# Order of the TensorE stages inside one software-pipelined step of stick-breaking attention in the gated block

A Trainium2 kernel in raw Bass, reviewed for correctness before it was run.

## The reference

~~~python
import jax, jax.numpy as jnp
from jax import lax
import numpy as np
import math
D_MODEL = 1024
BATCH = 1
SEQ = 512
DEPTH = 2
CHUNK = 64
Q_BLOCK = 128
N_MIXERS = 2
EPS = 1e-6
A_HEADS = 8
A_LAT = 128
IDX_HEADS = 8
IDX_DIM = 64
TOPK_MAX = 256
A_Q_COLS = A_HEADS * A_LAT
A_IN_COLS = A_Q_COLS + A_LAT + IDX_HEADS * IDX_DIM + IDX_DIM + IDX_HEADS
B_HEADS = D_MODEL // 256
B_DK = D_MODEL // B_HEADS
B_DV = 2 * B_DK
B_IN_COLS = 2 * D_MODEL + 2 * (B_HEADS * B_DV)
ROPE_BASE = 10000.0
D_FF = 2816
CONV_W = 3
N_A = (DEPTH + N_MIXERS - 1) // N_MIXERS
N_B = DEPTH // N_MIXERS
def rms_norm(x, g):
    xf = x.astype(jnp.float32)
    y = xf * lax.rsqrt(jnp.mean(xf * xf, axis=-1, keepdims=True) + EPS)
    return (y * g.astype(jnp.float32)).astype(x.dtype)
def dsa_mixer(h, w_in, q_g, k_g, iq_g, ik_g, w_out):
    bsz, seq, _ = h.shape
    topk = min(TOPK_MAX, seq // 4)
    proj = h @ w_in
    o1 = A_Q_COLS
    o2 = o1 + A_LAT
    o3 = o2 + IDX_HEADS * IDX_DIM
    o4 = o3 + IDX_DIM
    q = proj[..., :o1].reshape(bsz, seq, A_HEADS, A_LAT)
    c = proj[..., o1:o2]
    qi = proj[..., o2:o3].reshape(bsz, seq, IDX_HEADS, IDX_DIM)
    ki = rms_norm(proj[..., o3:o4], ik_g)
    wi = proj[..., o4:] * (IDX_HEADS ** -0.5 * IDX_DIM ** -0.5)
    q = rms_norm(q, q_g) * (A_LAT ** -0.5)
    k = rms_norm(c, k_g)
    qi = rms_norm(qi, iq_g)
    nb = seq // Q_BLOCK
    def to_blocks(a):
        return a.reshape(bsz, nb, Q_BLOCK, *a.shape[2:]).swapaxes(0, 1)
    t_blk = jnp.arange(seq, dtype=jnp.int32).reshape(nb, Q_BLOCK)
    key_pos = jnp.arange(seq, dtype=jnp.int32)
    gather = jax.vmap(lambda a, idx: a[idx])
    def block(args):
        qb, qib, wb, tb = args
        limit = (tb // CHUNK + 1) * CHUNK
        admissible = key_pos[None, :] < limit[:, None]
        rel = jax.nn.relu(jnp.einsum('bqhd,bsd->bqhs', qib, ki).astype(jnp.float32))
        score = jnp.einsum('bqhs,bqh->bqs', rel, wb.astype(jnp.float32))
        score = jnp.where(admissible[None], score, -jnp.inf)
        _, idx = lax.top_k(score, topk)
        valid = idx < limit[None, :, None]
        k_sel = gather(k, idx)
        v_sel = gather(c, idx)
        logits = jnp.einsum('bqhd,bqkd->bqhk', qb, k_sel).astype(jnp.float32)
        logits = jnp.where(valid[:, :, None, :], logits, -jnp.inf)
        p = jax.nn.softmax(logits, axis=-1).astype(v_sel.dtype)
        return jnp.einsum('bqhk,bqkd->bqhd', p, v_sel)
    o = lax.map(block, (to_blocks(q), to_blocks(qi), to_blocks(wi), t_blk))
    o = o.swapaxes(0, 1).reshape(bsz, seq, A_Q_COLS)
    return o @ w_out
def rotary(x):
    seq, d = x.shape[1], x.shape[-1]
    inv = 1.0 / (ROPE_BASE ** (jnp.arange(0, d, 2, dtype=jnp.float32) / d))
    ang = jnp.arange(seq, dtype=jnp.float32)[:, None] * inv[None, :]
    cos = jnp.cos(ang)[None, :, None, :]
    sin = jnp.sin(ang)[None, :, None, :]
    xf = x.astype(jnp.float32)
    x1, x2 = xf[..., : d // 2], xf[..., d // 2:]
    return jnp.concatenate([x1 * cos - x2 * sin, x1 * sin + x2 * cos], axis=-1)
def retention_mixer(h, w_in, out_g, w_out):
    bsz, seq, _ = h.shape
    nc = seq // CHUNK
    proj = h @ w_in
    dq = B_HEADS * B_DK
    dv = B_HEADS * B_DV
    q = rotary(proj[..., :dq].reshape(bsz, seq, B_HEADS, B_DK))
    k = rotary(proj[..., dq:2 * dq].reshape(bsz, seq, B_HEADS, B_DK)) * (B_DK ** -0.5)
    v = proj[..., 2 * dq:2 * dq + dv].reshape(bsz, seq, B_HEADS, B_DV).astype(jnp.float32)
    g = proj[..., 2 * dq + dv:]
    log_gamma = jnp.log1p(-(2.0 ** (-5.0 - jnp.arange(B_HEADS, dtype=jnp.float32))))
    pos = jnp.arange(CHUNK, dtype=jnp.float32)
    diff = pos[:, None] - pos[None, :]
    decay_intra = jnp.where(diff[None] >= 0,
                            jnp.exp(jnp.maximum(diff, 0.0)[None] * log_gamma[:, None, None]), 0.0)
    xi = jnp.exp((pos + 1.0)[:, None] * log_gamma[None, :])
    zeta = jnp.exp((CHUNK - 1.0 - pos)[:, None] * log_gamma[None, :])
    gamma_c = jnp.exp(CHUNK * log_gamma)
    qc = q.reshape(bsz, nc, CHUNK, B_HEADS, B_DK)
    kc = k.reshape(bsz, nc, CHUNK, B_HEADS, B_DK)
    vc = v.reshape(bsz, nc, CHUNK, B_HEADS, B_DV)
    s = jnp.einsum('bnqhd,bnkhd->bnhqk', qc, kc) * decay_intra[None, None]
    intra = jnp.einsum('bnhqk,bnkhe->bnqhe', s, vc)
    def step(state, inp):
        qn, kn, vn = inp
        cross = jnp.einsum('bqhd,bhde->bqhe', qn, state) * xi[None, :, :, None]
        state = state * gamma_c[None, :, None, None] + jnp.einsum(
            'bkhd,bkhe->bhde', kn * zeta[None, :, :, None], vn)
        return state, cross
    state0 = jnp.zeros((bsz, B_HEADS, B_DK, B_DV), jnp.float32)
    _, cross = lax.scan(step, state0, (qc.swapaxes(0, 1), kc.swapaxes(0, 1), vc.swapaxes(0, 1)))
    ret = (intra + cross.swapaxes(0, 1)).reshape(bsz, seq, B_HEADS, B_DV)
    ret = rms_norm(ret, out_g.reshape(B_HEADS, B_DV)).reshape(bsz, seq, dv)
    y = ret * jax.nn.silu(g.astype(jnp.float32))
    return y.astype(h.dtype) @ w_out
def conv_ffn(h, w_up, conv_w, conv_b, w_down):
    seq = h.shape[1]
    u = h @ w_up
    up = jnp.pad(u, ((0, 0), (CONV_W - 1, 0), (0, 0)))
    u = sum(up[:, j:j + seq] * conv_w[j] for j in range(CONV_W)) + conv_b
    a, b = u[..., :D_FF], u[..., D_FF:]
    return (jax.nn.silu(a) * b) @ w_down
def first_inputs(seed: int = 0) -> dict:
    key = jax.random.key(seed)
    ks = jax.random.split(key, 16)
    def nrm(k, shape, scale):
        return jax.random.normal(k, shape, jnp.float32) * scale
    return {
        'x': nrm(ks[0], (BATCH, SEQ, D_MODEL), 1.0),
        'norm_mix_g': 1.0 + nrm(ks[1], (DEPTH, D_MODEL), 0.02),
        'norm_ffn_g': 1.0 + nrm(ks[2], (DEPTH, D_MODEL), 0.02),
        'a_w_in': nrm(ks[3], (N_A, D_MODEL, A_IN_COLS), D_MODEL ** -0.5),
        'a_q_g': 1.0 + nrm(ks[4], (N_A, A_LAT), 0.02),
        'a_k_g': 1.0 + nrm(ks[5], (N_A, A_LAT), 0.02),
        'a_iq_g': 1.0 + nrm(ks[6], (N_A, IDX_DIM), 0.02),
        'a_ik_g': 1.0 + nrm(ks[7], (N_A, IDX_DIM), 0.02),
        'a_w_out': nrm(ks[8], (N_A, A_Q_COLS, D_MODEL), A_Q_COLS ** -0.5),
        'b_w_in': nrm(ks[9], (N_B, D_MODEL, B_IN_COLS), D_MODEL ** -0.5),
        'b_out_g': 1.0 + nrm(ks[10], (N_B, B_HEADS * B_DV), 0.02),
        'b_w_out': nrm(ks[11], (N_B, B_HEADS * B_DV, D_MODEL), (B_HEADS * B_DV) ** -0.5),
        'f_w_up': nrm(ks[12], (DEPTH, D_MODEL, 2 * D_FF), D_MODEL ** -0.5),
        'f_conv_w': nrm(ks[13], (DEPTH, CONV_W, 2 * D_FF), CONV_W ** -0.5),
        'f_conv_b': nrm(ks[14], (DEPTH, 2 * D_FF), 0.01),
        'f_w_down': nrm(ks[15], (DEPTH, D_FF, D_MODEL), D_FF ** -0.5),
    }
def first_block(x, norm_mix_g, norm_ffn_g, a_w_in, a_q_g, a_k_g, a_iq_g, a_ik_g, a_w_out,
              b_w_in, b_out_g, b_w_out, f_w_up, f_conv_w, f_conv_b, f_w_down):
    for i in range(DEPTH):
        h = rms_norm(x, norm_mix_g[i])
        j = i // N_MIXERS
        if i % N_MIXERS == 0:
            x = x + dsa_mixer(h, a_w_in[j], a_q_g[j], a_k_g[j], a_iq_g[j], a_ik_g[j], a_w_out[j])
        else:
            x = x + retention_mixer(h, b_w_in[j], b_out_g[j], b_w_out[j])
        x = x + conv_ffn(rms_norm(x, norm_ffn_g[i]), f_w_up[i], f_conv_w[i], f_conv_b[i], f_w_down[i])
    return x
DEPTH_2 = 1
SG_WIDTH = 512
SG_GROUPS = 8
SG_GROUP_DIM = SG_WIDTH // SG_GROUPS
CHUNK_2 = 128
CV_WIDTH = 512
CV_KERNEL = 31
SB_HEADS = 8
SB_HEAD_DIM = 64
SB_WIDTH = SB_HEADS * SB_HEAD_DIM
N_BRANCH = 3
FFN_KERNEL = 3
IN_COLS = 2 * SG_WIDTH + 2 * CV_WIDTH + 3 * SB_WIDTH + N_BRANCH * D_MODEL
def rms_norm_2(x, g):
    xf = x.astype(jnp.float32)
    y = xf * lax.rsqrt(jnp.mean(xf * xf, axis=-1, keepdims=True) + EPS)
    return (y * g.astype(jnp.float32)).astype(x.dtype)
def layer_norm(x, g, b):
    xf = x.astype(jnp.float32)
    mu = jnp.mean(xf, axis=-1, keepdims=True)
    xc = xf - mu
    y = xc * lax.rsqrt(jnp.mean(xc * xc, axis=-1, keepdims=True) + EPS)
    return (y * g.astype(jnp.float32) + b.astype(jnp.float32)).astype(x.dtype)
def causal_depthwise_conv(x, w, b):
    k_width, ch = w.shape
    y = lax.conv_general_dilated(
        x, w[:, None, :].astype(x.dtype), window_strides=(1,), padding=[(k_width - 1, 0)],
        dimension_numbers=("NWC", "WIO", "NWC"), feature_group_count=ch)
    return y + b.astype(x.dtype)
def chunked_spatial_gating(v, w_s, b_s):
    bsz, t, _ = v.shape
    vc = v.reshape(bsz, t // CHUNK_2, CHUNK_2, SG_GROUPS, SG_GROUP_DIM)
    tril = jnp.tril(jnp.ones((CHUNK_2, CHUNK_2), dtype=bool))
    w_m = jnp.where(tril[None], w_s, jnp.zeros_like(w_s)).astype(v.dtype)
    out = jnp.einsum("gts,bcsgd->bctgd", w_m, vc) + b_s.T.astype(v.dtype)[:, :, None]
    return out.reshape(bsz, t, SG_WIDTH)
def stick_breaking_attention(q, k, v):
    bsz, t, h, dh = q.shape
    q = q.transpose(0, 2, 1, 3)
    k = k.transpose(0, 2, 1, 3)
    v = v.transpose(0, 2, 1, 3)
    scale = 1.0 / math.sqrt(dh)
    outs = []
    for i in range(t // Q_BLOCK):
        ctx = (i + 1) * Q_BLOCK
        q_blk = q[:, :, i * Q_BLOCK:ctx]
        z = jnp.einsum("bhqd,bhkd->bhqk", q_blk, k[:, :, :ctx]).astype(jnp.float32) * scale
        q_pos = i * Q_BLOCK + jnp.arange(Q_BLOCK)
        k_pos = jnp.arange(ctx)
        mask = k_pos[None, :] < q_pos[:, None]
        log_1m_beta = jnp.where(mask, jax.nn.log_sigmoid(-z), 0.0)
        cs = lax.cumsum(log_1m_beta, axis=3)
        log_a = jax.nn.log_sigmoid(z) + (cs[..., -1:] - cs)
        a = jnp.where(mask, jnp.exp(log_a), 0.0)
        outs.append(jnp.einsum("bhqk,bhkd->bhqd", a.astype(v.dtype), v[:, :, :ctx]))
    o = jnp.concatenate(outs, axis=2)
    return o.transpose(0, 2, 1, 3).reshape(bsz, t, h * dh)
def second_inputs(seed: int = 0) -> dict:
    key = jax.random.key(seed)
    ks = jax.random.split(key, 24)
    f32 = jnp.float32
    L, D = DEPTH_2, D_MODEL
    def nrm(k, shape, scale):
        return jax.random.normal(k, shape, f32) * scale
    return {
        "x": jax.random.normal(ks[0], (BATCH, SEQ, D), f32),
        "ln1_g": 1.0 + nrm(ks[1], (L, D), 0.05),
        "w_in": nrm(ks[2], (L, D, IN_COLS), D ** -0.5),
        "b_gate": nrm(ks[3], (L, N_BRANCH, D), 0.1),
        "sg_ln_g": 1.0 + nrm(ks[4], (L, SG_WIDTH), 0.05),
        "sg_ln_b": nrm(ks[5], (L, SG_WIDTH), 0.05),
        "sg_w": nrm(ks[6], (L, SG_GROUPS, CHUNK_2, CHUNK_2), CHUNK_2 ** -0.5),
        "sg_b": 1.0 + nrm(ks[7], (L, SG_GROUPS, CHUNK_2), 0.1),
        "w_a_out": nrm(ks[8], (L, SG_WIDTH, D), SG_WIDTH ** -0.5),
        "cv_w": nrm(ks[9], (L, CV_KERNEL, CV_WIDTH), CV_KERNEL ** -0.5),
        "cv_b": nrm(ks[10], (L, CV_WIDTH), 0.05),
        "cv_ln_g": 1.0 + nrm(ks[11], (L, CV_WIDTH), 0.05),
        "cv_ln_b": nrm(ks[12], (L, CV_WIDTH), 0.05),
        "w_b_out": nrm(ks[13], (L, CV_WIDTH, D), CV_WIDTH ** -0.5),
        "q_norm_g": 1.0 + nrm(ks[14], (L, SB_HEAD_DIM), 0.05),
        "k_norm_g": 1.0 + nrm(ks[15], (L, SB_HEAD_DIM), 0.05),
        "w_c_out": nrm(ks[16], (L, SB_WIDTH, D), SB_WIDTH ** -0.5),
        "w_out": nrm(ks[17], (L, D, D), D ** -0.5),
        "ln2_g": 1.0 + nrm(ks[18], (L, D), 0.05),
        "w_up": nrm(ks[19], (L, D, 2 * D_FF), D ** -0.5),
        "ffn_conv_w": nrm(ks[20], (L, FFN_KERNEL, 2 * D_FF), FFN_KERNEL ** -0.5),
        "ffn_conv_b": nrm(ks[21], (L, 2 * D_FF), 0.05),
        "w_down": nrm(ks[22], (L, D_FF, D), D_FF ** -0.5),
    }
def second_block(x, ln1_g, w_in, b_gate, sg_ln_g, sg_ln_b, sg_w, sg_b, w_a_out,
              cv_w, cv_b, cv_ln_g, cv_ln_b, w_b_out, q_norm_g, k_norm_g, w_c_out,
              w_out, ln2_g, w_up, ffn_conv_w, ffn_conv_b, w_down):
    bsz, t, d = x.shape
    split_at = np.cumsum([2 * SG_WIDTH, 2 * CV_WIDTH, 3 * SB_WIDTH]).tolist()
    for l in range(DEPTH_2):
        h = rms_norm_2(x, ln1_g[l])
        z = h @ w_in[l]
        z_a, z_b, z_c, z_g = jnp.split(z, split_at, axis=-1)
        a = jax.nn.gelu(z_a)
        u, v = jnp.split(a, 2, axis=-1)
        v = layer_norm(v, sg_ln_g[l], sg_ln_b[l])
        y_a = (u * chunked_spatial_gating(v, sg_w[l], sg_b[l])) @ w_a_out[l]
        p, g_lin = jnp.split(z_b, 2, axis=-1)
        c = p * jax.nn.sigmoid(g_lin)
        c = causal_depthwise_conv(c, cv_w[l], cv_b[l])
        c = jax.nn.silu(layer_norm(c, cv_ln_g[l], cv_ln_b[l]))
        y_b = c @ w_b_out[l]
        q, k, vv = jnp.split(z_c, 3, axis=-1)
        q = rms_norm_2(q.reshape(bsz, t, SB_HEADS, SB_HEAD_DIM), q_norm_g[l])
        k = rms_norm_2(k.reshape(bsz, t, SB_HEADS, SB_HEAD_DIM), k_norm_g[l])
        vv = vv.reshape(bsz, t, SB_HEADS, SB_HEAD_DIM)
        y_c = stick_breaking_attention(q, k, vv) @ w_c_out[l]
        gates = jax.nn.sigmoid(z_g.reshape(bsz, t, N_BRANCH, d) + b_gate[l].astype(z_g.dtype))
        merged = gates[:, :, 0] * y_a + gates[:, :, 1] * y_b + gates[:, :, 2] * y_c
        x = x + merged @ w_out[l]
        h2 = rms_norm_2(x, ln2_g[l])
        up = causal_depthwise_conv(h2 @ w_up[l], ffn_conv_w[l], ffn_conv_b[l])
        gate, val = jnp.split(up, 2, axis=-1)
        x = x + (jax.nn.silu(gate) * val) @ w_down[l]
    return x
def setup_inputs(seed=0):
    out = dict(first_inputs(seed))
    for name, value in second_inputs(seed + 1).items():
        if name != "x":
            out[name + "_2"] = value
    return out
def reference(
    x, norm_mix_g, norm_ffn_g, a_w_in, a_q_g, a_k_g, a_iq_g, a_ik_g, a_w_out, b_w_in, b_out_g,
    b_w_out, f_w_up, f_conv_w, f_conv_b, f_w_down, ln1_g_2, w_in_2, b_gate_2, sg_ln_g_2,
    sg_ln_b_2, sg_w_2, sg_b_2, w_a_out_2, cv_w_2, cv_b_2, cv_ln_g_2, cv_ln_b_2, w_b_out_2,
    q_norm_g_2, k_norm_g_2, w_c_out_2, w_out_2, ln2_g_2, w_up_2, ffn_conv_w_2, ffn_conv_b_2,
    w_down_2,
):
    x = first_block(
        x, norm_mix_g, norm_ffn_g, a_w_in, a_q_g, a_k_g, a_iq_g, a_ik_g, a_w_out, b_w_in,
        b_out_g, b_w_out, f_w_up, f_conv_w, f_conv_b, f_w_down,
    )
    return second_block(
        x, ln1_g_2, w_in_2, b_gate_2, sg_ln_g_2, sg_ln_b_2, sg_w_2, sg_b_2, w_a_out_2, cv_w_2,
        cv_b_2, cv_ln_g_2, cv_ln_b_2, w_b_out_2, q_norm_g_2, k_norm_g_2, w_c_out_2, w_out_2,
        ln2_g_2, w_up_2, ffn_conv_w_2, ffn_conv_b_2, w_down_2,
    )
_drawn_inputs = setup_inputs
def setup_inputs(seed=0):
    import zlib
    import numpy as np
    out = dict(_drawn_inputs(seed))
    spreads = {}
    factors = {'a_q_g': 8.0,
     'a_k_g': 8.0,
     'b_out_g': 5.248,
     'f_conv_b': 4.351,
     'b_gate_2': 3.345,
     'sg_ln_g_2': 19.452,
     'sg_ln_b_2': 19.006,
     'cv_ln_g_2': 11.814,
     'cv_ln_b_2': 15.373,
     'q_norm_g_2': 61.638,
     'k_norm_g_2': 69.303,
     'sg_b_2': 6.705,
     'ln2_g_2': 5.458,
     'ffn_conv_b_2': 5.713}
    for name, (base, spread) in spreads.items():
        noise = np.random.default_rng([zlib.crc32(name.encode()), seed]).standard_normal(out[name].shape)
        drawn = base * np.exp(spread * noise) if base else spread * noise
        out[name] = __import__('jax').numpy.asarray(drawn.astype(out[name].dtype))
    for name, factor in factors.items():
        out[name] = (out[name] * factor).astype(out[name].dtype)
    return out
~~~

## The kernel before

This version passed the check below.

Parts that the change does not touch are left out, as marked.

~~~python
from contextlib import ExitStack
import numpy as np
from itertools import chain
import concourse.bass as bass
from concourse import mybir
F = mybir.dt.float32
R = mybir.dt.float32r
I = mybir.dt.int32
ALU = mybir.AluOpType
ACT = mybir.ActivationFunctionType
AX = mybir.AxisListType
T = 512
EPS = 1e-6
NEG = -1e30
GONE = -3e38
FT = 22
FFN_GROUPS = [(0, 8), (8, 16), (16, 22)]
RING = 3
STAGE = 2
LEAD = 2
NXW = 1024
def weight_units():
# ... lines 23 to 72 left out
PARAMS = [("nm0", 8), ("nf0", 8), ("nm1", 8), ("nf1", 8), ("ln1", 8), ("ln2", 8), ("aq", 1), ("ak", 1),
          ("aiq", 1), ("aik", 1), ("bog", 16), ("cvw", 124), ("cvb", 4), ("cvg", 4), ("cvlb", 4),
          ("bgate", 24), ("qn", 1), ("kn", 1)]
PCOL = {}
# ... lines 77 to 80 left out
NPAR = _c
FPN = 4 * 2 * FT
C_ID, C_ADM, C_STRICT, C_Z, C_H, C_ONE = 0, 128, 256, 384, 384 + 21, 384 + 21 + 30
NCON = C_ONE + 1
# ... lines 85 to 110 left out
STATS = ["bst", "ast", "r1", "r0", "r3", "r2", "cn", "cst"]
IQ_STATS = ["iq0", "iq1", "iq2", "iq3", "ik"]
class Plan:
# ... lines 114 to 184 left out
    def ahead(self, key, early=False):
        return self.index[key] + 1 + (RING if early else LEAD)
def bank(P, e, key, hold=False):
    b = P.free[0] if P.longest_free else min(P.free, key=lambda x: (x - P.turn) % 8)
    P.free.remove(b)
# ... lines 190 to 246 left out
def feature(P, e, key, rows, of=None, off=0, ready=None, hold=False):
    o = bank(P, e, key, hold)
    wh, wl = unit(P, e, of or key, ("feat", key))
    for n, (rh, rl) in enumerate(rows):
# ... lines 251 to 255 left out
def tokens(P, e, name, units):
    for u, key in enumerate(units):
        wh, wl = unit(P, e, key, ("tok", (name, u, 3)))
        for j in range(4):
            o = bank(P, e, (name, j), True) if u == 0 else P.ps((name, j))
            c = slice(128 * j, 128 * j + 128)
            for kk in range(2):
# ... lines 263 to 270 left out
    for j in range(4):
        drop(P, (name, j))
def stat_mm(P, e, name, n, row, src, ready, half=False, first=False):
    b = P.ps((name, "sum"))
    z = P.con(C_H + 14 - row, n) if half else P.con(C_Z + 10 - row, n)
    e.wait_ge(*P.at(*ready))
    for j in range(4):
        t = e.matmul(b[:, j * n:(j + 1) * n], src[:, j * 128:(j + 1) * 128], z, start=first and j == 0, stop=True,
                     skip_group_check=True)
    t.then_inc(*P.sig("stat", (name, row)))
def rows_mm(P, e, name, r):
    b = bank(P, e, (name, "rows"))
    y = P.small(name, 4 * r)[1]
    e.wait_ge(*P.at("rstd", name))
# ... lines 285 to 287 left out
def half_spread_mm(P, e, name, row, halves, rows):
    b = bank(P, e, (name, "spread", row))
    e.wait_ge(*P.at("rows_lo"))
    for n, part in enumerate(rows):
        t = e.matmul(b, halves[:, 64 * row:64 * row + 128], part, start=n == 0, stop=n == 1)
    t.then_inc(*P.sig("spread", (name, row)))
def spread_mm(P, e, name, r, row, hold=False):
    b = bank(P, e, (name, "spread", row), hold)
    y = P.small(name, 4 * r)[1]
    e.wait_ge(*P.at("rstd", name))
# ... lines 298 to 365 left out
def pe_sum(P, e, ph):
    bank(P, e, (ph, "sum"))
    stat_mm(P, e, ph, 1, 0, P.m["ACC"][:, :], ("acc", (ph, 7)), first=True)
def dve_norm(P, e, ph):
    dve_rstd(P, e, ph, 1, 1024, 0)
# ... lines 371 to 401 left out
def act_ffn(P, e, L, ph, after, g_end, sc_end):
    fp = P.m["FP"]
    def up(g):
        for p in range(*FFN_GROUPS[g]):
            s = 2 * (p % 2)
            for m, slot in ((p, s), (FT + p, s + 1)):
                key = ("up", L, m)
                if p == 0 and slot == 0:
                    hi_to(P, e, P.ahead(key))
                    act_root(P, e, ph, 1)
# ... lines 412 to 425 left out
            e.wait_ge(*P.at("mul", (L, p)))
            if p == 0 and g_end:
                e.wait_ge(*P.at(*g_end))
            if p == 16:
                e.wait_ge(*P.at("feat", ("dn", L, 0, 7)))
            e.activation(P.G(p % 16 * T), P.sc((s + 1) * T), ACT.Copy).then_inc(*P.sig("g_hi", (L, p)))
    def down(g):
        for m in range(8):
            key = ("dn", L, g, m)
            hi_to(P, e, P.ahead(key))
            if after and g == 2:
                act_x(P, e, after, m, ("x", key))
    up(0)
# ... lines 439 to 443 left out
def dve_ffn(P, e, L, ph, after, sc_end):
# ... lines 445 to 472 left out
    def down(g):
        for m in range(8):
            dve_add_x(P, e, ("dn", L, g, m), m, ("x", ("dn", L, g - 1, m)) if g else None)
            if after and g == 2 and m:
                dve_x(P, e, after, m - 1)
        if after and g == 2:
            dve_x(P, e, after, 7)
    up(0)
# ... lines 481 to 487 left out
R_SO = [0, 512, 896, 1152]
# ... lines 489 to 500 left out
def pe_ret(P, e):
    def qk_part(h, part, z):
        feature(P, e, ("bqk", 8 * part + 2 * h + z), P.hs(),
                ready=(lambda k: [("h_lo", ("nm1", k))]) if (h, part, z) == (0, 0, 0) else None, hold=h > 0 and part == 0)
    def out(h, mp, z):
        feature(P, e, ("bout", h, mp, z), [(r_y(P, h, i, 0), r_y(P, h, i, 1)) for i in range(4)],
# ... lines 507 to 514 left out
    for h in range(4):
        for _ in tokens(P, e, ("bv", h), [("bv", h, u) for u in range(4)]):
            pass
        for j in range(4):
            n, c = T - 128 * j, slice(128 * j, 128 * j + 128)
            o = bank(P, e, ("rs", h, j))[:, 0:n]
            if j == 0:
                for i in range(4):
# ... lines 523 to 528 left out
        for i in range(4):
            o = bank(P, e, ("ret", h, i), True)
            c = slice(128 * i, 128 * i + 128)
            for j in range(4):
# ... lines 533 to 539 left out
        def root():
            bank(P, e, (name, "sum"))
            stat_mm(P, e, name, 1, 0, P.m["ACC"][:, :], ("acc", (name, 3)), first=True)
        def spread():
            for i in range(4):
# ... lines 545 to 570 left out
def act_ret(P, e, after, g_end):
# ... lines 572 to 591 left out
    for h in range(4):
        for u in range(4):
            cast(("bv", h, u))
        for j in range(4):
            e.wait_ge(*P.at("tok", (("bv", h), 3, j)))
            if h and j == 0:
                e.wait_ge(*P.at("ret", (h - 1, 3)))
            e.activation(r_v(P, j, 0), P.ps((("bv", h), j)), ACT.Copy).then_inc(*P.sig("v_hi", (h, j)))
# ... lines 600 to 639 left out
def dve_ret(P, e, after, sc_end):
# ... lines 641 to 644 left out
    def turned(h, part):
        k1, k2 = (("bqk", 8 * part + 2 * h + z) for z in range(2))
        e.wait_ge(*P.at("feat", k1))
        if h == 0 and part == 0:
            e.wait_ge(*P.at("rot"))
        else:
# ... lines 651 to 686 left out
    for h in range(4):
# ... lines 688 to 727 left out
        for i in range(4):
# ... lines 729 to 732 left out
            e.tensor_tensor(P.TMP(t), r_sil(P, i), P.ps((name, "spread", 0)), ALU.mult).then_inc(*P.sig("y_norm", (h, i)))
            if h == 3 and i in (1, 3):
                add(2, *((2, 1) if i == 1 else (3, 0)))
            if i:
# ... lines 737 to 744 left out
        for mp in range(1 if h == 2 else 4):
            for z in range(2):
                m = 2 * mp + z
                add(h, mp, z)
                if h == 3 and m:
                    dve_x(P, e, after, m - 1)
    dve_x(P, e, after, 7)
# ... lines 752 to 754 left out
D_SCO = {1: S0, 2: S0 + 256, 3: S0 + 640}
D_WRK = {1: S0 + 1152, 2: S0 + 1408, 3: S0 + 1792}
D_GROUPS = [(0, 0, "B"), (2, 0, "A"), (1, 0, "B"), (2, 1, "H"), (1, 1, "B"), (3, 0, "A"), (3, 1, "H"), (0, 1, "B")]
D_ITEMS = [(qb, h) for qb, s, _ in D_GROUPS for h in range(4 * s, 4 * s + 4)]
D_STEPS = len(D_ITEMS) + 7
D_TOPK = 16
D_FILL = [(4, (3, 6)), (5, (3, 6)), (6, (4,)), (7, (4,))]
# ... lines 762 to 801 left out
def d_root(P, qb, h):
    y = P.small("ast" if h < 4 else "bst", 16)[1]
    return y[:, 4 * qb + h % 4:4 * qb + h % 4 + 1]
def d_filled(n, first=False):
    at = 0
    for h, cuts in D_FILL:
        if n == (at if first else at + len(cuts)):
            return h
        at += len(cuts) + 1
# ... lines 811 to 814 left out
def pe_dsa(P, e):
    def stat(name, n, row, key, half, first):
        stat_mm(P, e, name, n, row, P.SQ(P.slot_of("SQ", ("d", key))), ("sq", ("d", key)), half, first)
        P.end["SQ", ("d", key)] = ("stat", (name, row))
    def key_features():
        o = bank(P, e, ("aik",))
        wh, wl = unit(P, e, ("aik",), ("feat", ("aik",)))
        for k, (rh, rl) in enumerate(P.hs()):
# ... lines 823 to 826 left out
    def key_stat():
        b, src = bank(P, e, ("ik", "sum")), P.SQ(P.slot_of("SQ", ("d", ("aik",))))
        e.wait_ge(*P.at("sq", ("d", ("aik",))))
        for j in range(4):
            t = e.matmul(b[:, j:j + 1], src[0:64, j * 128:(j + 1) * 128], P.m["CON"][0:64, C_ONE:C_ONE + 1],
                         start=j == 0, stop=True, skip_group_check=True)
        t.then_inc(*P.sig("stat", ("ik", 0)))
        P.end["SQ", ("d", ("aik",))] = ("stat", ("ik", 0))
    def query_stat(j):
        bank(P, e, (f"iq{j}", "sum"))
        stat(f"iq{j}", 2, 0, ("aiq", j), True, True)
    def index(j):
# ... lines 839 to 842 left out
        for qb in (1, 2, 3):
            n, c = 128 * (qb + 1), slice(128 * qb, 128 * qb + 128)
            for z in range(2):
                p = slice(64 * z, 64 * z + 64)
                o = bank(P, e, ("ix", j, z, qb))[:, 0:n]
                mm3(e, o, d_iq(P, j, 0)[p, c], d_iq(P, j, 1)[p, c], d_ik(P, 0)[p, 0:n], d_ik(P, 1)[p, 0:n], True,
                    True).then_inc(*P.sig("ix", (j, z, qb)))
    def weights_turn():
        o = bank(P, e, ("wi",))
        e.wait_ge(*P.at("wi_raw"))
        for j in range(4):
# ... lines 854 to 872 left out
    def keys():
        bank(P, e, ("kst", "sum"))
        stat("kst", 1, 0, ("ac",), False, True)
    half_feature(P, e, ("aq", 0), P.hs(), keys)
    drop(P, ("ik", "spread", 0))
    bank(P, e, ("ast", "sum"), True)
    def first_query():
        stat("ast", 4, 0, ("aq", 0), False, True)
        spread_mm(P, e, "kst", 1, 0)
    half_feature(P, e, ("aq", 1), P.hs(), first_query)
    o = bank(P, e, ("ct",))
    e.wait_ge(*P.at("raw"))
    for j in range(4):
# ... lines 886 to 890 left out
    def logits(k, qb, h):
        n, c = 128 * (qb + 1), slice(128 * qb, 128 * qb + 128)
        o = bank(P, e, ("lg", k))[:, 0:n]
        if k == 0:
            e.wait_ge(*P.at("k_lo"))
# ... lines 896 to 901 left out
    def turn(k, qb, h):
        o = bank(P, e, ("tn", k))
        e.wait_ge(*P.at("diag", k))
        for kt in range(qb + 1):
# ... lines 906 to 908 left out
    def values(k, qb, h):
        if h % 4 != 3:
            return
        s, c = h // 4, slice(128 * qb, 128 * qb + 128)
        o = bank(P, e, ("vl", qb, s))
        e.wait_ge(*P.at("p_hi" if d_whole(k) else "p_lo", k))
        if k == 3:
# ... lines 916 to 928 left out
    for n in range(D_STEPS):
# ... lines 930 to 937 left out
        if h == 4:
            bank(P, e, ("bst", "sum"), True)
        if h:
            stat("bst", 4, h - 4, ("aq", h), False, h == 4)
# ... lines 942 to 954 left out
def act_dsa(P, e, after):
# ... lines 956 to 1039 left out
    def values(k, qb, h):
# ... lines 1041 to 1044 left out
        e.wait_ge(*P.at("values", k // 4))
        e.activation(hi, P.ps(("vl", qb, s)).rearrange("p (h c) -> p h c", h=4), ACT.Copy).then_inc(
            *P.sig("o_hi", (qb, s)))
    for n in range(D_STEPS):
# ... lines 1049 to 1062 left out
def dve_dsa(P, e, after):
# ... lines 1064 to 1071 left out
    def sums(j):
        for qb in (1, 2, 3):
            for z in range(2):
# ... lines 1075 to 1083 left out
                else:
                    if z == 0 and qb == 1:
                        e.wait_ge(*P.at("wi", j + 1))
                    e.wait_ge(*P.at("ix_sum", (qb, h - 1)))
# ... lines 1088 to 1106 left out
    def largest():
        m8 = P.m["SM"][:, 416:424]
        for qb in (2, 1, 3):
            n = 128 * (qb + 1)
            s, w = P.sc(D_SCO[qb], n), P.sc(D_WRK[qb], n)
            src = s
            for it in range(D_TOPK):
                e.wait_ge(*P.at("tk", (qb, it, 1)))
                e.max(m8, src).then_inc(*P.sig("tk", (qb, it, 0)))
                e.wait_ge(*P.at("tk", (qb, it, 0)))
                e.match_replace(w, m8, src, GONE).then_inc(*P.sig("tk", (qb, it + 1, 1)))
                src = w
                if it < D_TOPK - 1:
                    yield
            e.wait_ge(*P.at("tk", (qb, D_TOPK, 1)))
# ... lines 1122 to 1167 left out
    def logits(k, qb, h):
# ... lines 1169 to 1173 left out
        if k >= 4:
            e.wait_ge(*P.at("p_turn", k - 4))
        if qb and h % 4 == 0:
            e.wait_ge(*P.at("mask", qb))
        if k in (0, 12):
# ... lines 1179 to 1197 left out
    def values(k, qb, h):
# ... lines 1199 to 1202 left out
        e.wait_ge(*P.at("o_hi", (qb, s)))
        e.tensor_tensor(lo, P.ps(("vl", qb, s)).rearrange("p (h c) -> p h c", h=4), hi.bitcast(F),
                        ALU.subtract).then_inc(*P.sig("o_lo", (qb, s)))
        P.end["ps", ("vl", qb, s)] = ("o_lo", (qb, s))
    for n in range(D_STEPS):
        if n < len(D_ITEMS) and D_ITEMS[n][0]:
            while ("mask", D_ITEMS[n][0]) not in P.value:
                step(1)
# ... lines 1211 to 1219 left out
        dve_add_x(P, e, ("aout", m), m, None)
        if m:
            dve_x(P, e, after, m - 1)
    dve_x(P, e, after, 7)
def pool_dsa(P, e):
    def cast(key):
        lo_to(P, e, P.ahead(key))
    def query(h):
        e.wait_ge(*P.at("q_hi", h))
        e.tensor_tensor(d_q(P, h, 1), d_raw(P, h), d_q(P, h, 0).bitcast(F), ALU.subtract).then_inc(*P.sig("q_lo", h))
    for key in [("aik",)] + [("aiq", j) for j in range(4)] + [("ac",), ("aq", 0)]:
        cast(key)
    query(0)
    cast(("aq", 1))
    query(1)
    e.wait_ge(*P.at("k_hi", 0))
    e.tensor_tensor(d_k(P, 1), P.TMP(P.slot_of("TMP", ("k", 0))), d_k(P, 0).bitcast(F), ALU.subtract).then_inc(
        *P.sig("k_lo"))
    cast(("aq", 2))
    e.wait_ge(*P.at("c_hi"))
    e.tensor_tensor(d_c(P, 1), d_c_whole(P), d_c(P, 0).bitcast(F), ALU.subtract).then_inc(*P.sig("c_lo"))
    query(2)
    cast(("aq", 3))
    query(3)
    for n in range(D_STEPS):
        for k in (n - 2, n - 1) if n % 2 == 0 and 2 <= n <= len(D_ITEMS) else ():
            cl = d_col(P, k % 4)
            if k % 2 == 0:
                e.wait_ge(*P.at("p_rec", k + 1))
            if k >= 4:
                e.wait_ge(*P.at("p_turn", k - 4))
            e.tensor_scalar(d_dg(P, k % 4), P.con(C_ID), cl[:, 2:3], 1.0, ALU.mult, ALU.mult).then_inc(
                *P.sig("diag", k))
        if d_filled(n, True):
            cast(("aq", d_filled(n, True)))
        if d_filled(n):
            query(d_filled(n))
    for m in range(8):
        lo_to(P, e, P.ahead(("aout", m)))
def c_ya(P, k, lo):
    return P.G((k * 2 + lo) * T)
def c_cc(P, k, lo):
    return P.G(4096 + (k * 2 + lo) * T)
def c_qq(P, k, lo):
    return P.G(8192 + (k * 2 + lo) * T)
def c_kk(P, k, lo):
    return P.G(12288 + (k * 2 + lo) * T)
def c_vv(P, j, lo):
    return P.cut("GF", 1024 + (lo * 4 + j) * T)
def c_mg(P, k, lo):
    return P.G((12288 if k < 4 else 0) + (k % 4 * 2 + lo) * T)
def c_conv(P):
    return P.ps(("conv",))
def c_pre(P, i):
    return P.sc(2048 + i * 544, 542)
def c_gt(P, i):
    return P.sc(3136 + i * T)
def c_stats(P, j):
    return [P.m["SM"][:, 436 + 12 * j + a:436 + 12 * j + b] for a, b in ((0, 6), (6, 8), (8, 9), (9, 10))]
def c_sg(P, a, n):
    return P.m["X"][:, a:a + n]
def c_soft(P, hd, kt):
    return P.sc(2048 + T * hd if kt % 2 == 0 else 5120 + 384 * hd, T - 128 * kt)
def c_soft_hi(P, hd, kt):
    n = T - 128 * kt
    return P.cut("SC", 3072 + T * hd, n) if kt % 2 == 0 else P.cut("WS", 2048 + 384 * hd, n)
def c_soft_lo(P, hd, kt):
    n = T - 128 * kt
    return P.cut("SC", 4096 + T * hd, n) if kt % 2 == 0 else P.cut("SQ", T, n) if hd else P.cut("GF", T, n)
def c_sums(P, rest):
    return P.cut("WS", 2816 + 128 * rest, 128)
def c_halves(P):
    return P.G(5120, 1024)[0:16, :]
def c_rows(P, lo):
    return P.G(4096 + T * lo)[0:16, :]
def c_p(P, n):
    return P.SQ(0)[:, 0:n]
def c_p_lo(P, n):
    return P.cut("SQ", 0, n)
def c_p_hi(P, n):
    return P.cut("ACC", 0, n)
C_PAIRS = (0, 4, 1, 5, 2, 6, 3, 7)
C_ITEMS = [(pair, kt, hd) for pair in range(4) for kt in (3, 2, 1, 0) for hd in range(2)]
C_STEPS = len(C_ITEMS) + 3
C_FIRST = 3
def c_slots():
    places = [p for p in range(C_FIRST, 48) if p % 6 != 4][:C_STEPS]
    assert len(places) == C_STEPS
    return [places.index(p) if p in places else None for p in range(48)]
C_SLOT = c_slots()
def c_stage(n, d):
    if 0 <= n - d < len(C_ITEMS):
        pair, kt, hd = C_ITEMS[n - d]
        return n - d, pair, kt, hd, T - 128 * kt
def pe_gated(P, e):
    def conv_input(k):
        if k != 2:
            feature(P, e, ("cp", k), P.hs(), ready=(lambda j: [("h_lo", ("ln1", j))]) if k == 0 else None)
        if k == 0:
            pe_sum(P, e, "ln1")
        if k == 1:
            spread_mm(P, e, "ln1", 1, 0)
        feature(P, e, ("cgl", k), P.hs())
    bank(P, e, ("conv",), True)
    conv_input(0)
    conv_input(1)
    for _ in tokens(P, e, "sv", [("sv", u) for u in range(4)]):
        pass
    for m in range(4):
        feature(P, e, ("su", m), P.hs())
    feature(P, e, ("cp", 2), P.hs(), hold=True)
    for m in range(4):
        col = slice(128 * m, 128 * m + 128)
        if m == 0:
            e.wait_ge(*P.at("sw_lo"))
        for z in range(2):
            o = bank(P, e, ("gtg", m, z))
            for c in range(2):
                cc = 2 * z + c
                if m == 0:
                    e.wait_ge(*P.at("sv_lo", cc))
                t = mm3(e, o[:, 256 * c:256 * c + 256], c_qq(P, cc, 0)[:, col], c_qq(P, cc, 1)[:, col],
                        P.G(12288 + 256 * m, 256), P.G(13312 + 256 * m, 256), True, True)
            t.then_inc(*P.sig("gtg", (m, z)))
    conv_input(2)
    drop(P, ("cp", 2))
    conv_input(3)
    bank(P, e, ("cst", "sum"), True)
    def stat(m):
        stat_mm(P, e, "cst", 16, 2 * m, P.SQ(P.slot_of("SQ", ("c", m))), ("sq", ("c", m)), True, m == 0)
        P.end["SQ", ("c", m)] = ("stat", ("cst", 2 * m))
    for m in range(8):
        feature(P, e, ("cqk", m), P.hs())
        if m:
            stat(m - 1)
    def mean():
        o = bank(P, e, ("cmean",))
        one = P.con(C_ONE, 1).to_broadcast([128, 128])
        e.wait_ge(*P.at("tap", ("sum", 3)))
        e.matmul(o, one, P.m["ACC"][:, :], start=True, stop=True).then_inc(*P.sig("c_mean"))
        drop(P, ("conv",))
    def deviation():
        bank(P, e, ("cn", "sum"))
        stat_mm(P, e, "cn", 1, 0, P.m["ACC"][:, :], ("acc", ("cn", 3)), first=True)
    toks = tokens(P, e, "cv", [("cv", u) for u in range(4)])
    next(toks)
    stat(7)
    drop(P, ("cst", "sum"))
    next(toks)
    rows_mm(P, e, "cst", 16)
    mean()
    next(toks)
    def pair(i):
        for m in C_PAIRS[2 * i:2 * i + 2]:
            if m == 0:
                e.wait_ge(*P.at("halves"))
            half_spread_mm(P, e, "cst", 2 * m, c_halves(P), [c_rows(P, lo) for lo in range(2)])
    pair(0)
    next(toks)
    next(toks, None)
    deviation()
    pair(1)
    def logits(n):
        heads = []
        for k, pr, kt, hd, w in (c_stage(n, 0), c_stage(n + 1, 0)):
            p, keys = slice(64 * hd, 64 * hd + 64), slice(128 * kt, 128 * kt + 128)
            heads.append((bank(P, e, ("az", k), True)[:, 0:w], [c_kk(P, pr, lo)[p, keys] for lo in range(2)],
                          [c_qq(P, pr, lo)[p, 128 * kt:T] for lo in range(2)]))
        if kt == 3:
            e.wait_ge(*P.at("cq_lo", pr))
            e.wait_ge(*P.at("cq_lo", 4 + pr))
        for kl, ql in ((0, 0), (0, 1), (1, 0)):
            for z, kk, qq in heads:
                e.matmul(z, kk[kl], qq[ql], start=kl + ql == 0, stop=False)
        for hd, (z, _, _) in enumerate(heads):
            e.matmul(z[:, 0:128], P.m["CR"][:, 128:256], P.m["CR"][:, 0:128], start=False, stop=True).then_inc(
                *P.sig("az", n + hd))
    def attend(n):
        if n % 2 == 0 and n < len(C_ITEMS):
            logits(n)
        if it := c_stage(n, 3):
            k, pr, kt, hd, w = it
            o = (bank(P, e, ("pv", (pr, hd)), True) if kt == 3 else P.ps(("pv", (pr, hd))))[:, 128 * kt:T]
            if k < 8 and hd == 0:
                e.wait_ge(*P.at("vv_lo", kt))
            e.wait_ge(*P.at("p_split", (k, 1)))
            for first, vl, p in ((kt == 3, 0, c_p_hi(P, w)), (False, 0, c_p_lo(P, w)), (False, 1, c_p_hi(P, w))):
                t = e.matmul(o, c_vv(P, kt, vl)[:, 128 * pr:128 * pr + 128], p, start=first, stop=True,
                             skip_group_check=True)
            t.then_inc(*P.sig("pv", k))
        if it := c_stage(n, 2):
            k, pr, kt, hd, w = it
            z = P.ps(("az", k))
            if kt < 3:
                e.wait_ge(*P.at("a_sp", k))
                for part in (c_soft_hi(P, hd, kt + 1), c_soft_lo(P, hd, kt + 1)):
                    e.matmul(z[:, 128:w], c_sums(P, 1), part, start=False, stop=True, skip_group_check=True)
            e.wait_ge(*P.at("v_lo", k))
            for part in (c_soft_hi(P, hd, kt), c_soft_lo(P, hd, kt)):
                t = e.matmul(z[:, 0:w], c_sums(P, 0), part, start=False, stop=True, skip_group_check=True)
            t.then_inc(*P.sig("a_tri", k))
            drop(P, ("az", k))
        if (it := c_stage(n, 3)) and it[2] == 0:
            drop(P, ("pv", (it[1], it[3])))
    P.longest_free = True
    slots, place = iter(C_SLOT), [0]
    def last_rows():
        spread_mm(P, e, "cn", 1, 0)
        pair(2)
    early = {0: last_rows, 1: lambda: pair(3)}
    def slot(bi):
        if bi < 2 and (n := next(slots)) is not None:
            attend(n)
        if place[0] in early:
            early[place[0]]()
        place[0] += 1
    for bi, acts, low in ((0, c_ya, "ya_lo"), (1, c_cc, "cc_lo"), (2, c_qq, "o_split")):
        for mp in range(4):
            for m in (2 * mp, 2 * mp + 1):
                half_feature(P, e, ("gate", bi, m), P.hs(), lambda: slot(bi))
                slot(bi)
            for z in range(2):
                if bi == 2 and mp + z == 0:
                    e.wait_ge(*P.at("o_split", (3, 1)))
                feature(P, e, ("y", bi, mp, z), [(acts(P, k, 0), acts(P, k, 1)) for k in range(4)], of=("y", bi, mp),
                        off=4 * z, ready=(lambda k: [(low, k)]) if bi < 2 and mp + z == 0 else None)
                slot(bi)
    P.longest_free = False
    for m in range(8):
        feature(P, e, ("wo2", m), [(c_mg(P, k, 0), c_mg(P, k, 1)) for k in range(8)],
                ready=(lambda k: [("mg_lo", k)]) if m == 0 else None)
def half_feature(P, e, key, rows, mid, at=4):
    for n, _ in enumerate(half_steps(P, e, key, rows, at)):
        if n == 0:
            mid()
def half_steps(P, e, key, rows, *cuts):
    o = bank(P, e, key, True)
    wh, wl = unit(P, e, key, ("feat", key))
    for n, (rh, rl) in enumerate(rows):
        if n in cuts:
            yield
        w = slice(128 * n, 128 * n + 128)
        t = mm3(e, o, wh[:, w], wl[:, w], rh, rl, n == 0, n == len(rows) - 1)
    t.then_inc(*P.sig("feat", key))
    drop(P, key)
    yield
def c_scale(P):
    return P.GF(0)
def act_gated(P, e, after):
    def cast(key, early=False):
        hi_to(P, e, P.ahead(key, early))
    def sigmoid(k):
        e.wait_ge(*P.at("c_gin", k))
        pre = c_pre(P, k % 2)[:, 30:542]
        e.activation(pre, pre, ACT.Sigmoid).then_inc(*P.sig("c_sig", k))
    act_root(P, e, "ln1", 1)
    cast(("cp", 0))
    cast(("cgl", 0))
    cast(("cp", 1))
    act_scale(P, e, "ln1", c_scale(P))
    sigmoid(0)
    cast(("cgl", 1))
    sigmoid(1)
    for u in range(4):
        cast(("sv", u))
    halves = P.con(C_ID, 16, 16).unsqueeze(2).to_broadcast([16, 16, 64])
    e.activation(c_halves(P).rearrange("p (r c) -> p r c", c=64), halves, ACT.Copy).then_inc(*P.sig("halves"))
    e.wait_ge(*P.at("sw"))
    e.activation(P.G(12288, 1024), c_sg(P, 3 * T + 128, 1024), ACT.Copy).then_inc(*P.sig("sw_hi"))
    for j in range(4):
        e.wait_ge(*P.at("tok", ("sv", 3, j)))
        e.activation(P.ps(("sv", j)), P.ps(("sv", j)), ACT.Gelu_apprx_tanh, scale=P.root(j)).then_inc(*P.sig("sv_gelu", j))
    cast(("su", 0))
    for j in range(4):
        e.wait_ge(*P.at("sv_var", j))
        e.activation(c_stats(P, j)[3], c_stats(P, j)[2], ACT.Sqrt).then_inc(*P.sig("sv_root", j))
        if j == 0:
            cast(("su", 1))
    for j in range(4):
        e.wait_ge(*P.at("sv_norm", j))
        e.activation(c_qq(P, j, 0), c_gt(P, j), ACT.Copy).then_inc(*P.sig("sv_hi", j))
    for m in range(4):
        e.wait_ge(*P.at("su_in", m))
        e.wait_ge(*P.at("sv_lo", m))
        e.activation(c_gt(P, m), P.ps(("su", m)), ACT.Gelu_apprx_tanh).then_inc(*P.sig("su_gelu", m))
        P.end["ps", ("su", m)] = ("su_gelu", m)
        cast(("su", m + 2) if m < 2 else ("cp", 2) if m == 2 else ("cgl", 2))
    for m in range(4):
        e.wait_ge(*P.at("sg_mul", m))
        e.activation(c_ya(P, m, 0), P.TMP(P.slot_of("TMP", ("sg", m))), ACT.Copy).then_inc(*P.sig("ya_hi", m))
    cast(("cp", 3))
    sigmoid(2)
    cast(("cgl", 3))
    sigmoid(3)
    for m in range(8):
        if m == 6:
            e.preload_act_table_set("sqrt_and_others")
        key = ("cqk", m)
        cast(key)
        if m == 0:
            for ev in (("ya_lo", 3), ("sv_lo", 3), ("sw_lo", None)):
                e.wait_ge(*P.at(*ev))
        e.wait_ge(*P.at("feat", key))
        e.activation(P.X(m), P.ps(key), ACT.Copy).then_inc(*P.sig("cq_raw", m))
        act_square(P, e, ("c", m), P.ps(key), ("feat", key))
        P.end["ps", key] = ("sq", ("c", m))
    cast(("cv", 0))
    cast(("cv", 1))
    act_root(P, e, "cst", 16)
    e.wait_ge(*P.at("rows_mm", "cst"))
    e.activation(c_rows(P, 0), P.ps(("cst", "rows"))[0:16, :], ACT.Copy).then_inc(*P.sig("halves", "rows"))
    def pair(i):
        for m in C_PAIRS[2 * i:2 * i + 2]:
            e.wait_ge(*P.at("cq_n", m))
            e.activation(c_qq(P, m, 0) if m < 4 else c_kk(P, m - 4, 0), P.X(m), ACT.Copy).then_inc(*P.sig("cq_hi", m))
    def squares():
        for k in range(4):
            e.wait_ge(*P.at("c_centred", k))
            if k == 0:
                e.activation(P.m["ACC"][:, :], P.sc(0), ACT.Square).then_inc(*P.sig("acc0", "cn"))
            else:
                act_square(P, e, ("cn", k), P.sc(k * T), ("c_centred", k))
    cast(("cv", 2))
    squares()
    pair(0)
    cast(("cv", 3))
    for j in range(4):
        e.wait_ge(*P.at("tok", ("cv", 3, j)))
        e.activation(c_vv(P, j, 0), P.ps(("cv", j)), ACT.Identity, scale=P.root(j)).then_inc(*P.sig("vv_hi", j))
    act_root(P, e, "cn", 1)
    pair(1)
    cast(("gate", 0, 0))
    def silus():
        for k in range(4):
            e.wait_ge(*P.at("c_normed", k))
            e.activation(P.sc(k * T), P.sc(k * T), ACT.Silu, bias=P.par("cvlb", k)).then_inc(*P.sig("c_silu", k))
    def silu_hi(k):
        e.wait_ge(*P.at("c_silu", k))
        e.activation(c_cc(P, k, 0), P.sc(k * T), ACT.Copy).then_inc(*P.sig("cc_hi", k))
    pair(2)
    pair(3)
    early = {1: silus}
    def attend(n):
        if it := c_stage(n, 1):
            k, pr, kt, hd, w = it
            u = c_soft(P, hd, kt)
            if k % 2 == 0:
                if k >= 2:
                    e.wait_ge(*P.at("v_lo", k - 2))
                e.wait_ge(*P.at("az", k))
                e.activation(u, P.ps(("az", k))[:, 0:w], ACT.Abs).then_inc(*P.sig("a_abs", k))
            e.wait_ge(*P.at("a_abs" if k % 2 == 0 else "a_abs_dve", k))
            e.activation(u, u, ACT.Exp, scale=-1.0).then_inc(*P.sig("a_e", k))
            e.wait_ge(*P.at("a_e", k))
            e.activation(u, u, ACT.Ln, bias=1.0).then_inc(*P.sig("a_ln", k))
        if it := c_stage(n, 2):
            k, pr, kt, hd, w = it
            if k == 0:
                e.wait_ge(*P.at("acc", ("cn", 3)))
            e.wait_ge(*P.at("a_tri", k))
            e.activation(c_p(P, w), P.ps(("az", k))[:, 0:w], ACT.Exp).then_inc(*P.sig("a_exp", k))
            P.end["ps", ("az", k)] = ("a_exp", k)
        if it := c_stage(n, 1):
            k, pr, kt, hd, w = it
            if k >= 2:
                e.wait_ge(*P.at("a_tri", k - 2))
            e.wait_ge(*P.at("a_sp", (k, 1) if kt < 3 else k))
            e.activation(c_soft_hi(P, hd, kt), c_soft(P, hd, kt), ACT.Copy).then_inc(*P.sig("v_hi", k))
        if it := c_stage(n, 3):
            k, pr, kt, hd, w = it
            if kt == 0:
                p = slice(64 * hd, 64 * hd + 64)
                e.wait_ge(*P.at("pv", k))
                e.activation(c_qq(P, pr, 0)[p, :], P.ps(("pv", (pr, hd)))[p, :], ACT.Copy).then_inc(
                    *P.sig("o_hi2", (pr, hd)))
    slots, away, place = iter(C_SLOT), [True], [0]
    def slot(bi):
        if bi < 2 and (n := next(slots)) is not None:
            if away[0] and (c_stage(n, 1) or c_stage(n, 2)):
                e.preload_act_table_set("natural_log_exp_and_others")
                away[0] = False
            attend(n)
        if place[0] in early:
# ... lines 1603 to 1633 left out
def dve_gated(P, e, after, sc_end):
# ... lines 1635 to 1769 left out
    for j in range(4):
        e.wait_ge(*P.at("vv_hi", j))
        e.scalar_tensor_tensor(c_vv(P, j, 1), P.ps(("cv", j)), P.root(j), c_vv(P, j, 0).bitcast(F), ALU.mult,
                               ALU.subtract).then_inc(*P.sig("vv_lo", j))
        P.end["ps", ("cv", j)] = ("vv_lo", j)
    dve_rstd(P, e, "cn", 1, 512, 0)
    pair(1)
# ... lines 1777 to 1779 left out
    def attend(n):
        if it := c_stage(n, 1):
            k, pr, kt, hd, w = it
            z, u = P.ps(("az", k))[:, 0:w], c_soft(P, hd, kt)
            if k % 2:
# ... lines 1785 to 1791 left out
            if kt < 3:
                e.wait_ge(*P.at("a_sp", k))
                e.tensor_tensor(u[:, 128:w], u[:, 128:w], c_soft(P, hd, kt + 1), ALU.add).then_inc(*P.sig("a_sp", (k, 1)))
        if it := c_stage(n, 2):
            k, pr, kt, hd, w = it
            if k == 0:
                e.wait_ge(*P.at("stat", ("cn", 0)))
            e.wait_ge(*P.at("a_exp", k))
            e.tensor_copy(c_p_hi(P, w), c_p(P, w)).then_inc(*P.sig("p_split", (k, 0)))
            e.wait_ge(*P.at("p_split", (k, 0)))
            e.tensor_tensor(c_p_lo(P, w), c_p(P, w), c_p_hi(P, w).bitcast(F), ALU.subtract).then_inc(
                *P.sig("p_split", (k, 1)))
        if it := c_stage(n, 1):
            k, pr, kt, hd, w = it
            if k >= 2:
                e.wait_ge(*P.at("a_tri", k - 2))
            e.wait_ge(*P.at("v_hi", k))
            e.tensor_tensor(c_soft_lo(P, hd, kt), c_soft(P, hd, kt), c_soft_hi(P, hd, kt).bitcast(F),
                            ALU.subtract).then_inc(*P.sig("v_lo", k))
        if it := c_stage(n, 3):
            k, pr, kt, hd, w = it
            if kt == 0:
                p = slice(64 * hd, 64 * hd + 64)
                e.wait_ge(*P.at("o_hi2", (pr, hd)))
                e.tensor_tensor(c_qq(P, pr, 1)[p, :], P.ps(("pv", (pr, hd)))[p, :], c_qq(P, pr, 0)[p, :].bitcast(F),
                                ALU.subtract).then_inc(*P.sig("o_split", (pr, hd)))
                P.end["ps", ("pv", (pr, hd))] = ("o_split", (pr, hd))
    slots = iter(C_SLOT)
    def slot(bi):
        if bi < 2 and (n := next(slots)) is not None:
            attend(n)
    for bi in range(3):
# ... lines 1824 to 2015 left out
def program(nc, x, w, par, fp, con, rot, sg, out):
    dram = {"x": x, "w": w, "par": par, "fp": [fp[L] for L in range(3)], "con": con, "rot": rot, "sg": sg, "out": out,
            "xs": nc.dram_tensor("xs", (128, 8 * T), F, kind="Internal").ap()}
    with ExitStack() as ctx:
        mem = {}
        for name, n, dt in (("H", 8192, R), ("G", 16384, R), ("GF", 5120, F), ("WH", RING * NXW, R), ("WL", RING * NXW, R),
# ... lines 2022 to 2025 left out
            mem[name] = ctx.enter_context(nc.sbuf_tensor(name, [128, n], dt))
# ... lines 2027 to 2030 left out
        mem["banks"] = [ctx.enter_context(nc.psum_tensor(f"ps{i}", [128, T], F))[:, :] for i in range(8)]
# ... lines 2032 to 2034 left out
        sems = {s: ctx.enter_context(nc.semaphore("s_" + s)) for s in counted.count}
        P = Plan(mem, dram, counted, sems)
# ... lines 2037 to 2078 left out
def kernel(**inputs):
# ... lines 2080 to 2083 left out
    args = {k: nc.dram_tensor("in_" + k, a.shape, F, kind="ExternalInput").ap() for k, a in arrays.items()}
    out = nc.dram_tensor("out", (1024, T), F, kind="ExternalOutput").ap()
# ... lines 2086 to 2089 left out
~~~

## The change

Each call of `attend(n)` in `pe_gated` runs three pipeline stages for different items: logits for a new pair, the triangular cumulative-sum matmuls for item n−2, and the value matmuls for item n−3. The change issues the triangular sums before the value product. ScalarE can then start the exponential of item n−2 sooner, while TensorE fills the time with the value matmuls of the older item. The arithmetic and the set of signals stay the same.

~~~diff
--- before.py
+++ after.py
@@ -1396,18 +1396,8 @@
                 *P.sig("az", n + hd))
     def attend(n):
         if n % 2 == 0 and n < len(C_ITEMS):
             logits(n)
-        if it := c_stage(n, 3):
-            k, pr, kt, hd, w = it
-            o = (bank(P, e, ("pv", (pr, hd)), True) if kt == 3 else P.ps(("pv", (pr, hd))))[:, 128 * kt:T]
-            if k < 8 and hd == 0:
-                e.wait_ge(*P.at("vv_lo", kt))
-            e.wait_ge(*P.at("p_split", (k, 1)))
-            for first, vl, p in ((kt == 3, 0, c_p_hi(P, w)), (False, 0, c_p_lo(P, w)), (False, 1, c_p_hi(P, w))):
-                t = e.matmul(o, c_vv(P, kt, vl)[:, 128 * pr:128 * pr + 128], p, start=first, stop=True,
-                             skip_group_check=True)
-            t.then_inc(*P.sig("pv", k))
         if it := c_stage(n, 2):
             k, pr, kt, hd, w = it
             z = P.ps(("az", k))
             if kt < 3:
@@ -1418,8 +1408,18 @@
             for part in (c_soft_hi(P, hd, kt), c_soft_lo(P, hd, kt)):
                 t = e.matmul(z[:, 0:w], c_sums(P, 0), part, start=False, stop=True, skip_group_check=True)
             t.then_inc(*P.sig("a_tri", k))
             drop(P, ("az", k))
+        if it := c_stage(n, 3):
+            k, pr, kt, hd, w = it
+            o = (bank(P, e, ("pv", (pr, hd)), True) if kt == 3 else P.ps(("pv", (pr, hd))))[:, 128 * kt:T]
+            if k < 8 and hd == 0:
+                e.wait_ge(*P.at("vv_lo", kt))
+            e.wait_ge(*P.at("p_split", (k, 1)))
+            for first, vl, p in ((kt == 3, 0, c_p_hi(P, w)), (False, 0, c_p_lo(P, w)), (False, 1, c_p_hi(P, w))):
+                t = e.matmul(o, c_vv(P, kt, vl)[:, 128 * pr:128 * pr + 128], p, start=first, stop=True,
+                             skip_group_check=True)
+            t.then_inc(*P.sig("pv", k))
         if (it := c_stage(n, 3)) and it[2] == 0:
             drop(P, ("pv", (it[1], it[3])))
     P.longest_free = True
     slots, place = iter(C_SLOT), [0]
~~~

## The check

The check is the build for the chip, then a run in the instruction-level simulator with its race detector on. The run must end, and the outputs must be finite and agree with the reference within bounds. The ways it can end:

A. it passes
B. a data race: two accesses to the same memory (SBUF, PSUM or DRAM) that nothing orders, a PSUM bank conflict among them
C. a semaphore race: a wait that different increments can meet, or an increment or clear that is not ordered with a wait and can change what the wait sees
D. deadlock or hang: instructions wait on each other for ever, whether the build finds the cycle, the simulator stops, or the run times out
E. NaN or inf turns up in an output or on the way
F. wrong values: finite, but they differ from the reference by more than the check allows
G. a read of memory that was never written or still holds another tile's data, or an access out of bounds
H. the build refuses the kernel: no space, an operand or instruction that the hardware rules do not allow, or a check of the builder such as low-precision accumulation
I. the chip stops the program with an error

## The review, before the run

**What moved.** At step n the PE order was logits(n), pv(n−3), tri(n−2). It is now logits(n), tri(n−2), pv(n−3). The check needed is whether any consumer of `a_tri` relied on pv having been issued first.

**Split probability buffers (least trusted place).** `c_p` is `P.SQ(0)[:, 0:n]`, `c_p_lo` is `P.cut("SQ", 0, n)` and `c_p_hi` is `P.cut("ACC", 0, n)`. None depends on the item, so there is one copy of each, and hi and lo are reused by every item.
- Writers: ScalarE exp(k) writes SQ after `e.wait_ge(*P.at("a_tri", k))`. VectorE copies to ACC after `a_exp` k, then subtracts in place in SQ and signals `p_split (k, 1)`.
- Reader: pv(k) on TensorE, three matmuls that read ACC, SQ, ACC.
- The read after the write is ordered by `e.wait_ge(*P.at("p_split", (k, 1)))`.
- The write after the read, exp(k+1) against pv(k), has no wait of its own. `("pv", k)` is awaited by ScalarE only in the `kt == 0` branch, after that step's exp.

In the old order, step k+3 issued pv(k) and then tri(k+1). Matmuls complete in program order (the Trainium skill, "PSUM — Partial Sum Buffer"), so `a_tri` k+1 implied that pv(k) had finished reading. That was the only release of the buffer. In the new order `a_tri` k+1 fires before pv(k) is issued.

With numbers, at n = 3: PE runs tri(1), signals `a_tri` 1, then issues pv(0). ScalarE at its step 3 waits for `a_tri` 1 and writes SQ[0:128]. Nothing places that write after pv(0)'s second matmul, which reads SQ[0:128]. VectorE then waits for `a_exp` 1 and overwrites ACC[0:128], which pv(0)'s first and third matmuls read.

Other ScalarE waits do not help.
- `az` n−1 is issued by PE at step n−1 or earlier, before pv(n−3).
- `v_lo`, `a_sp` and `a_abs_dve` come from work that does not depend on pv(n−3).
- Weight casts wait for an older unit to leave the ring, not for the value product of the current step.

The pattern repeats for nearly every one of the 32 items. Only the last pv has no later exp.

The overlap is also real in time. pv(n−3) rarely waits: VectorE runs p_split(n−3) before v_lo(n−2), which tri(n−2) already awaited. So pv and the next exp start from almost the same moment.

**Checked and found safe.**
- exp(k+1) against VectorE's use of SQ for item k: tri(k+1) waits for `v_lo` k+1, which VectorE issues after `p_split (k, 1)`.
- `c_soft_hi`, `c_soft_lo`: the releases through `a_tri` k−2 are unchanged, because pv does not read them.
- `c_qq` overwritten by the output: `o_hi2` still waits for `("pv", k)`.
- `az` bank: the release is still `a_exp`. Dropping it before the pv allocation lowers peak bank demand in the steps that allocate a pv bank.
- `pv` bank: still held from kt = 3 to kt = 0, and the drop still follows the last pv.
- Accumulation: `start=kt == 3` on the first matmul of the group is unchanged. The triangular matmuls use a different, held bank.
- Semaphore counts: the same signals occur once each, and the plan's positions are recomputed from the new order.
- Deadlock: tri(n−2) needs v_lo(n−2), whose chain reaches only TensorE work issued before tri(n−2). No cycle appears.
- Shapes, dtypes and initialisation are untouched.

If the detector did not stop the run, wrong values would be the next symptom, since pv(k) could mix in item k+1's probabilities.

Chances: A 4%, B 90%, C 1%, D 1%, E 1%, F 2%, G 0.5%, H 0.5%, I 0%.

Forecast: B

## The result

The version failed with a data race.

~~~text
RaceCondition: Single-core race (core 0)
WRITE(SQ) without proper synchronization with prior op READ(SQ_cut_54) which is PE instruction #6845, but this WRITE is only synchronized with PE instructions through #6843.
Prior Instruction I-7883 :  PE Matmult out=[dt.float32@ps4_set+384:[[512, 128], [1, 128]]] in=[dt.float32r@SQ_cut_54_set:[[1024, 128], [1, 128]], dt.float32r@GF_cut_51_set+2560:[[5120, 128], [1, 128]]] start_tensor_calc=False stop_tensor_calc=True tile_size=(128, 128) tile_position=(0, 0) 
Current Instruction I-13329 : ACT Activation wait:S[s_a_tri]>=2 out=[dt.float32@SQ_set:[[1024, 128], [1, 128]]] in=[dt.float32@ps6_set:[[512, 128], [1, 128]], 0, 1, 0] func=ActivationFunctionType.Exp  update:S[s_a_exp]++1
~~~

## The repair

A later version passed the same check. Against the failing version:

~~~diff
--- before.py
+++ after.py
@@ -1571,18 +1571,20 @@
             e.wait_ge(*P.at("a_abs" if k % 2 == 0 else "a_abs_dve", k))
             e.activation(u, u, ACT.Exp, scale=-1.0).then_inc(*P.sig("a_e", k))
             e.wait_ge(*P.at("a_e", k))
             e.activation(u, u, ACT.Ln, bias=1.0).then_inc(*P.sig("a_ln", k))
         if it := c_stage(n, 2):
             k, pr, kt, hd, w = it
             if k == 0:
                 e.wait_ge(*P.at("acc", ("cn", 3)))
             e.wait_ge(*P.at("a_tri", k))
+            if k:
+                e.wait_ge(*P.at("pv", k - 1))
             e.activation(c_p(P, w), P.ps(("az", k))[:, 0:w], ACT.Exp).then_inc(*P.sig("a_exp", k))
             P.end["ps", ("az", k)] = ("a_exp", k)
         if it := c_stage(n, 1):
             k, pr, kt, hd, w = it
             if k >= 2:
                 e.wait_ge(*P.at("a_tri", k - 2))
             e.wait_ge(*P.at("a_sp", (k, 1) if kt < 3 else k))
             e.activation(c_soft_hi(P, hd, kt), c_soft(P, hd, kt), ACT.Copy).then_inc(*P.sig("v_hi", k))
         if it := c_stage(n, 3):
~~~

## Why

**Fault.** `c_p` is `P.SQ(0)[:, 0:n]`, `c_p_lo` is `P.cut("SQ", 0, n)` and `c_p_hi` is `P.cut("ACC", 0, n)`. None of them depends on the item, so all 32 items share one SQ area and one ACC area. ScalarE writes SQ in the exponential of item k. VectorE splits it into ACC and back into SQ, and TensorE reads both in the value product of item k. The write for item k+1 may start only when that product has finished reading.

Before the change, no wait named this. Directly before this exponential ScalarE waited for `e.wait_ge(*P.at("a_tri", k))`, and at item 0 also for `("acc", ("cn", 3))`. At each TensorE step the value product of item n−3 stood in front of the triangular sums of item n−2. The `a_tri` signal of item k+1 therefore came after the value product of item k. The move put the sums first, so the same wait no longer covers the product.

**The message, counted out.** The items start with pair 0, kt 3, hd 0 and then hd 1, both with width 512 − 384 = 128.
- The current instruction is an `Exp` of width 128 into SQ with `wait:S[s_a_tri]>=2`. Each item signals `a_tri` once, so this is item 1.
- The prior read has output offset 384 = 128 · 3. Its weights are at GF offset 2560 = 1024 + (0 · 4 + 3) · 512, and its moving operand is the SQ cut with `start_tensor_calc=False`. That is the second value matmul, with `c_p_lo`, at kt 3 of pair 0.
- Item 1's own value product waits for its split, which follows its exponential, so the prior read belongs to item 0.

At step 3 TensorE issues the two triangular matmuls of item 1, and the second signals `a_tri`. It then issues the three value matmuls of item 0. If #6843 is that signalling matmul, #6844 reads ACC and #6845 reads SQ. The message fits: the write is "only synchronized with PE instructions through #6843".

**Repair.** The lines are `if k:` and `e.wait_ge(*P.at("pv", k - 1))`, placed before the exponential. `pv` is signalled by the last of the three value matmuls. So the write to SQ now follows both reads of ACC and the read of SQ by the previous item. VectorE's copy into ACC waits for `a_exp` k, so ACC is covered through the same wait. The guard is needed because item 0 has no predecessor. This is a real order between reader and writer, not a silenced check. The repaired version keeps the new TensorE order, so the order alone was not illegal; it lacked a release for the buffers.

No cycle arises from the shared buffers. The product of item k−1 waits for the split of item k−1, which comes from the exponential of item k−1, not of item k. That the repaired run ends agrees with this.

The diff moves no other line. The wait for `("acc", ("cn", 3))` at item 0 protects an earlier use and plays no part.

**Not settled.** The report names one race. The matching overwrite of ACC and the repeats at later items follow from reading; not run to a report. No timing is shown. The exponential again waits for the previous item's value product, so whether any of the intended gain remains is open. Two alternating copies of the SQ and ACC areas, if space allows, would put the reuse two items apart, where `a_tri` of item k+2 again comes after the value product of item k; that would still rest on the TensorE order, and it was not run.

## On a chip

Yes, it could do harm: the value product of one item could multiply by the next item's unsplit or half-split probabilities and give wrong sums. This rests on the code, which leaves the write and the read unordered, and on the Trainium skill, "Trainium Architecture — The Big Picture", which says the engines run in parallel and that unsynchronised access to the same memory is a real hazard. Whether the write would overtake the read in practice is not shown.

## The review in hindsight

The review was right, and the run reports the pair it worked out: the exponential of item 1 on ScalarE against the second value matmul of item 0, on SQ. The deciding step was noting that the split buffers are not indexed by item, then asking what released them: "The write after the read, exp(k+1) against pv(k), has no wait of its own." From there it saw that the old TensorE order had been the only release. It also went through other ScalarE waits group by group instead of supposing that some wait would cover it.

One safe line is argued thinly. "Dropping it before the pv allocation lowers peak bank demand" does not ask whether the value product could then be given the bank just dropped, whose release is `a_exp` of the same step. `longest_free` selects `P.free[0]`, by its name the bank free for longest, which speaks against it while another bank is free, but the review does not say so. The result does not turn on this point.

## What to carry to other kernels

When instructions on one engine change places, list for every semaphore they signal what each waiter was getting for free from the earlier instructions on that engine. Matmuls complete in program order, so a wait on a later matmul also covers the matmuls issued before it, and a reorder can remove that cover without touching any wait. DMAs do not give such cover in general: their completion is not FIFO per issuing engine. Look first at buffers that carry no item index: check for each that the next write is ordered after every earlier read, on each engine that reads it. A wait that names the reader, as the repair does with `pv`, does not rest on where the triangular sums are issued.
